# A change to a kernel

A Trainium2 kernel in raw Bass. Each change is traced through the code before it is run; then its result is given, and at the end why.

## The inputs

From the reference program:

~~~python
D_MODEL = 1024
BATCH = 1
SEQ = 512
DEPTH = 2
CHUNK = 64
Q_BLOCK = 128
HEAD_DIM = 64
HEADS_FOX = 6
HEADS_SB = 5
HEADS_DSA = 5
IDX_HEADS = 8
IDX_DIM = 64
DSA_TOPK_MAX = 256
D_FF = 4 * D_MODEL
PLE_DIM = 256
ROPE_THETA = 10000.0
LN_EPS = 1e-5
N_BRANCH = 3
NEG = -1e30
DEEPNORM_ALPHA = (2 * DEPTH) ** 0.25
DEEPNORM_BETA = (8 * DEPTH) ** -0.25
W_FOX = HEADS_FOX * HEAD_DIM
W_SB = HEADS_SB * HEAD_DIM
W_DSA = HEADS_DSA * HEAD_DIM
IN_SPLITS = (W_FOX, W_FOX, W_FOX, HEADS_FOX,
             W_SB, W_SB, W_SB,
             W_DSA, HEAD_DIM, HEAD_DIM,
             IDX_HEADS * IDX_DIM, IDX_DIM, IDX_HEADS,
             N_BRANCH * D_MODEL)
C_IN = sum(IN_SPLITS)
D_NSA = 512
D_LRU = 512
D_CONV = 512
D_MIX = D_NSA + D_LRU + D_CONV
N_HEADS = D_NSA // HEAD_DIM
N_KV = 2
N_REP = N_HEADS // N_KV
KV_W = N_KV * HEAD_DIM
L_CMP = 32
S_CMP = 16
CMP_HIDDEN = 256
L_SLC = 64
K_SEL = 16
WINDOW = 512
LRU_BLOCKS = 8
LRU_BLOCK_W = D_LRU // LRU_BLOCKS
LRU_CONV = 4
def setup_inputs(seed=0):
    out = dict(first_inputs(seed))
    for name, value in second_inputs(seed + 1).items():
        if name != "x":
            out[name + "_2"] = value
    return out
def setup_inputs(seed=0):
    import zlib
    import numpy as np
    out = dict(_drawn_inputs(seed))
    spreads = {}
    factors = {'b_forget': 2.748,
     'norm_g_2': 3.154,
     'b_gate_2': 22.011,
     'cmp_pos_2': 8.0,
     'lru_b_a_2': 25.983,
     'lru_b_i_2': 8.0,
     'conv_dw_b_2': 5.063,
     'conv_ln_g_2': 8.0,
     'conv_ln_b_2': 8.0,
     'final_g_2': 8.051,
     'lru_conv_b_2': 2.795}
    for name, (base, spread) in spreads.items():
        noise = np.random.default_rng([zlib.crc32(name.encode()), seed]).standard_normal(out[name].shape)
        drawn = base * np.exp(spread * noise) if base else spread * noise
        out[name] = __import__('jax').numpy.asarray(drawn.astype(out[name].dtype))
    for name, factor in factors.items():
        out[name] = (out[name] * factor).astype(out[name].dtype)
    return out
~~~

## The kernel

This version passes the check below. Parts that the changes do not touch are left out, as marked.

~~~python
from contextlib import ExitStack
import math
import numpy as np
import concourse.bass as bass
from concourse import mybir
F32 = mybir.dt.float32
F32R = mybir.dt.float32r
BF16 = mybir.dt.bfloat16
I32 = mybir.dt.int32
ALU = mybir.AluOpType
ACT = mybir.ActivationFunctionType
AX = mybir.AxisListType.X
P = 128
SEQ = 512
D = 1024
# ... lines 16 to 59 left out
CONV_K, LRU_K = 31, 4
UC_W, UP_W = CONV_K - 1 + SEQ, LRU_K - 1 + SEQ
# ... lines 62 to 65 left out
PB_DW, PB_DWB, PB_LNG, PB_LNB, PB_POS, PB_N = 41, 165, 169, 173, 177, 209
# ... lines 67 to 69 left out
def plan(nc, ctx):
    S = Plan()
    S.nc = nc
# ... lines 73 to 77 left out
    S.raw = [at(f"w_raw{s}", [P, W], F32, 4 * s) for s in range(SLOTS)]
    S.wh = [at(f"w_hi{s}", [P, W], F32R, 16 + 4 * s) for s in range(SLOTS)]
    S.wl = [at(f"w_lo{s}", [P, W], F32R, 32 + 4 * s) for s in range(SLOTS)]
    S.xh = at("x_hi", [P, KT * SEQ], F32R, 48)
    S.xl = at("x_lo", [P, KT * SEQ], F32R, 64)
    S.gates = at("gates", [P, 3 * KT * SEQ], F32, 80)
    S.ml = at("merged_lo", [P, KT * SEQ], F32R, 80)
    S.plep = at("ple_proj", [P, KT * SEQ], F32, 80)
    S.qkv = at("proj", [P, A_NPROJ * SEQ], F32, 96)
    S.t = at("ln_in", [P, KT * SEQ], F32, 96)
    S.yacc = at("ffn_sum", [P, KT * SEQ], F32, 96)
    S.praw = at("p_raw", [P, 2 * SEQ], F32, 112)
    S.ph = at("p_hi", [P, 2 * SEQ], F32R, 116)
    S.pl = at("p_lo", [P, 2 * SEQ], F32R, 120)
    S.r = [at(f"idx_relu{e}", [P, SEQ], F32, 96 + 2 * e) for e in range(2)]
    S.sacc = at("idx_sum", [P, 9 * P], F32, 100)
    S.nz = [at(f"neg_abs{e}", [P, n], F32, kb) for e, n, kb in ((0, 3 * P, WK + 16.5), (1, SEQ, 128))]
    S.score = at("idx_score", [P, 9 * P], F32, 140)
    S.dmask = at("sparse_mask", [P, 9 * P], BF16, 144.5)
    S.rh = at("rhs_hi", [P, KT * SEQ], F32R, 130)
    S.rl = at("rhs_lo", [P, KT * SEQ], F32R, 146)
    S.vt = at("v_tok", [P, QB * A_NVT * P], F32, 148)
    S.otok = at("o_tok", [P, QB * D], F32, 162)
    S.mh = at("merged_hi", [P, KT * SEQ], F32R, 162)
    S.cos = at("cos", [P, SEQ], F32, 178)
    S.sin = at("sin", [P, SEQ], F32, 180)
    S.con = at("constants", [P, C_N], F32, 182)
    S.ones = at("ones", [P, P], F32, 185.75)
    S.negones = at("neg_ones", [P, P], F32, 186.25)
    S.idb = at("ident_bf", [P, P], BF16, 186.75)
    S.causb = at("causal_bf", [P, P], BF16, 187)
    S.strictb = at("strict_bf", [P, P], BF16, 187.25)
    S.chunkb = at("chunk_bf", [P, P], BF16, 187.5)
    S.wk = [at(f"work{n}", [P, SEQ], F32, WK + 2 * n) for n in range(8)]
    S.sp = at("softplus_sum", [P, 11 * P], F32, WK + 6)
    S.stk_w = at("stick_weights", [P, 10 * P], F32, WK + 11.5)
    S.c = at("log_f_sum", [P, SEQ], F32, WK + 16)
# ... lines 115 to 118 left out
    S.prmA = small("params_a", DEPTH * PA_N)
    S.cur = small("params_cur", PA_N)
    S.nm = [small(f"neg_max{e}", 1) for e in range(4)]
    S.rs = [small(f"row_sum{e}", 1) for e in range(4)]
    S.rinv = [small(f"row_inv{e}", 1) for e in range(2)]
    S.top = [small(f"top8_{b}", 8) for b in range(3)]
    S.tick = small("tick", 32)
    S.eps = small("ln_eps", 1)
    S.res = at("residual", [P, KT * SEQ], F32, 80)
    S.q = at("b_q", [P, 4 * SEQ], F32, 96)
    S.kv = {n: at(f"b_{n}", [P, SEQ], F32, 104 + 2 * i) for i, n in enumerate(("kc", "ks", "kw", "vc", "vs", "vw", "gl"))}
    S.vbd = at("cmp_values", [P, 2 * 4 * HD], F32, 104)
    S.vtok = {"s": at("b_vs_tok", [P, SEQ], F32, 174.75), "w": at("b_vw_tok", [P, SEQ], F32, 112)}
    S.gate = at("b_gate_tok", [P, QB * 3 * B_HEADS], F32, 116)
    S.cmx, S.csum = (at(f"cmp_{n}", [P, QB * B_HEADS], F32, 116.5 + d) for n, d in (("max", 0), ("sum", 0.25)))
    S.mnh, S.mnl = at("nsa_hi", [P, 4 * SEQ], F32R, 96), at("nsa_lo", [P, 4 * SEQ], F32R, 104)
    S.zl, S.zc, S.zn = (at(f"silu_z_{n}", [P, 4 * SEQ], F32, 118 + 8 * i) for i, n in enumerate(("lru", "conv", "nsa")))
    S.uc = at("glu_out", [P, 4 * UC_W], F32, 142)
    S.ls = at("lru_tanh", [P, 4 * SEQ], F32, 142)
    S.ot2 = at("b_o_tok", [P, QB * 512], F32, 142)
    S.cacc = at("conv_sum", [P, 4 * SEQ], F32, 150.5)
    S.up = at("lru_in", [P, 4 * UP_W], F32, 158.5)
    S.la = at("lru_log_a", [P, 4 * SEQ], F32, 158.5)
    S.xc = at("lru_conv", [P, 4 * SEQ], F32, 166.75)
    S.xch, S.xcl = at("lru_conv_hi", [P, 4 * SEQ], F32R, 142), at("lru_conv_lo", [P, 4 * SEQ], F32R, 158.5)
    S.hkh, S.hkl = (at(f"cmp_hid_k_{n}", [P, 2 * NB2], F32R, 176.75 + d) for n, d in (("hi", 0), ("lo", 0.5)))
    S.kcb = at("cmp_keys", [P, HD], F32, 177.75)
    S.blk = [at(f"cmp_blocks_{n}", [P, 16 * NB2], F32, WK + 4 * i) for i, n in enumerate("kv")]
    S.lri, S.lrt = at("lru_i", [P, 4 * SEQ], F32, 48), at("lru_tmp", [P, 4 * SEQ], F32, 64)
    S.lnsq = [S.kv["vc"], S.kv["vw"]]
    S.hvh, S.hvl = (at(f"cmp_hid_v_{n}", [P, SEQ], F32R, WK + 2 * i) for i, n in ((1, "hi"), (2, "lo")))
    S.pos = at("positions", [P, SEQ], I32, WK + 8)
    S.prmB = at("params_b", [P, SEQ], F32, WK + 16)
    S.cmask = small("cmp_mask", QB * 32)
    S.curB = small("params_b_cur", PB_N)
    S.lam = [small(f"lam{n}", 4) for n in range(5)]
    S.rg = [small(f"gate_inv{e}", 1) for e in range(2)]
    S.eps2, S.halfpi, S.tiny = small("rms_eps", 1), small("half_pi", 1), small("tiny", 1)
    S.ps = [nc.alloc_psum_tensor(f"bank{n}", [P, SEQ], F32) for n in range(8)]
    S.X = S.ps[4:]
    def sem(name):
        return ctx.enter_context(nc.semaphore(name))
    def ring(name):
        return [sem(f"{name}{s}") for s in range(SLOTS)]
    S.raw_landed, S.hi_ready, S.lo_ready = ring("raw_landed"), ring("hi_ready"), ring("lo_ready")
    S.unit_done, S.bank_free = ring("unit_done"), ring("bank_free")
    S.sem = sem
    S.con_landed = sem("con_landed")
    S.x_ready = sem("x_ready")
    S.scaled = sem("scaled")
    S.rot_ready = sem("rot_ready")
    S.rope_done = sem("rope_done")
    S.vt_ready = sem("vt_ready")
    S.vt_done = sem("vt_done")
    S.logf_in = sem("logf_in")
    S.logf_out = sem("logf_out")
    S.idx_ready = sem("idx_ready")
    S.relu_done = sem("relu_done")
    S.idx_acc = sem("idx_acc")
    S.mask_ready = sem("mask_ready")
    S.fox_staged = sem("fox_staged")
    S.fox_aug = sem("fox_aug")
    S.s_staged = sem("s_staged")
    S.d_staged = sem("d_staged")
    S.stk_z = sem("stk_z")
    S.stk_na = sem("stk_na")
    S.stk_ln = sem("stk_ln")
    S.stk_sp = sem("stk_sp")
    S.stk_c = sem("stk_c")
    S.stk_a = sem("stk_a")
    S.stk_o = sem("stk_o")
    S.stk_oev = sem("stk_oev")
    S.ot_ready = sem("ot_ready")
    S.ot_hi = sem("ot_hi")
    S.ot_done = sem("ot_done")
    S.merge_x = sem("merge_x")
    S.merge_done = sem("merge_done")
    S.t_ready = sem("t_ready")
    S.ln_mean = sem("ln_mean")
    S.ln_d = sem("ln_d")
    S.ln_sq = sem("ln_sq")
    S.ln_var = sem("ln_var")
    S.ln_std = sem("ln_std")
    S.ln_y = sem("ln_y")
    S.ln_hi = sem("ln_hi")
    S.ffn_act = sem("ffn_act")
    S.ffn_h = sem("ffn_h")
    S.p_landed = sem("p_landed")
    S.p_ready = sem("p_ready")
    S.y_ready = sem("y_ready")
    S.out_done = sem("out_done")
    S.pb_landed = sem("pb_landed")
    S.ang_ready = sem("ang_ready")
    S.tab_ready = sem("tab_ready")
    S.res_ready = sem("res_ready")
    S.rms_sq = sem("rms_sq")
    S.rms_var = sem("rms_var")
    S.rms_std = sem("rms_std")
    S.rms_y = sem("rms_y")
    S.rms_hi = sem("rms_hi")
    S.lam_in = sem("lam_in")
    S.lam_out = sem("lam_out")
    S.glu_done = sem("glu_done")
    S.bvt_ready = sem("bvt_ready")
    S.bvt_done = sem("bvt_done")
    S.gl_done = sem("gl_done")
    S.gate_tanh = sem("gate_tanh")
    S.q0_zero = sem("q0_zero")
    S.b_rot_ready = sem("b_rot_ready")
    S.b_rope_done = sem("b_rope_done")
    S.xc_split = sem("xc_split")
    S.lru_ready = sem("lru_ready")
    S.lru_gate = sem("lru_gate")
    S.nla_ready = sem("nla_ready")
    S.a_ready = sem("a_ready")
    S.b2_ready = sem("b2_ready")
    S.beta_ready = sem("beta_ready")
    S.lru_scanned, S.lru_done = sem("lru_scanned"), sem("lru_done")
    S.blk_raw = [sem(f"blk_raw_{n}") for n in "kv"]
    S.blk_ready = sem("blk_ready")
    S.hid_act = sem("hid_act")
    S.hid_turned = sem("hid_turned")
    S.hid_split = sem("hid_split")
    S.kcb_ready = sem("kcb_ready")
    S.vbd_ready = sem("vbd_ready")
    S.cs_ready = sem("cs_ready")
    S.cexp_in = sem("cexp_in")
    S.cexp_out = sem("cexp_out")
    S.cp_ready = sem("cp_ready")
    S.cpt_ready = sem("cpt_ready")
    S.cpt_copied = sem("cpt_copied")
# ... lines 250 to 255 stand in the diff
    S.cl_var = sem("cl_var")
    S.cl_std = sem("cl_std")
    S.cl_y = sem("cl_y")
    S.cl_hi = sem("cl_hi")
    S.un_ready = sem("un_ready")
    S.first_out, S.first_added = sem("first_out"), sem("first_added")
    S.mc_y = sem("mc_y")
    S.mc_hi = sem("mc_hi")
    S.mc_ready = sem("mc_ready")
    S.q_staged = sem("q_staged")
    S.q_zero = sem("q_zero")
    S.bt_ready = sem("bt_ready")
    S.mn_y = sem("mn_y")
    S.mn_hi = sem("mn_hi")
    S.mn_ready = sem("mn_ready")
    S.y_done = sem("y_done")
    S.nsa = SoftmaxSems(sem, "nsa")
    S.fox = SoftmaxSems(sem, "fox")
    S.dsa = SoftmaxSems(sem, "dsa")
    return S
class SoftmaxSems:
    def __init__(self, sem, stage):
        self.s = sem(f"{stage}_scores")
        self.max = sem(f"{stage}_max")
        self.p = sem(f"{stage}_probs")
        self.pt = sem(f"{stage}_turned")
        self.ptc = [sem(f"{stage}_turned_copied_{n}") for n in ("even", "odd")]
        self.o = sem(f"{stage}_out_ready")
        self.out = sem(f"{stage}_out_used")
class Step:
    def __init__(self, b, qk, v, norm, scale=None, ready=()):
        self.b = b
        self.ready = ready
        self.qk = qk
        self.v = v
        self.norm = norm
        self.scale = scale
def cols(t, j, n=SEQ, w=None):
    w = n if w is None else w
    return t[:, j * n:j * n + w] if isinstance(j, int) else t[:, bass.ds(j * n, w)]
def pe_unit(S, pe, u, g, out, rh, rl, ready=None, n0=0):
    s = u % SLOTS
    pe.wait_ge(S.lo_ready[s], g + 1)
    pe.wait_ge(S.bank_free[s], g + 1)
    for k in range(KT):
        if ready:
            pe.wait_ge(ready, n0 + k + 1)
        pe_tile(S, s, k, out, rh, rl, k, k == 0, k == KT - 1)
    return S.last
def pe_tile(S, s, w, out, rh, rl, k, first, last, lo=0, hi=P):
    nc = S.nc
    wh, wl = (t[s][lo:hi, w * P:(w + 1) * P] for t in (S.wh, S.wl))
    xh, xl = (t[lo:hi, k * SEQ:(k + 1) * SEQ] if isinstance(k, int) else t[lo:hi, bass.ds(k * SEQ, SEQ)] for t in (rh, rl))
    nc.tensor.matmul(out, wh, xh, start=first, stop=False)
    nc.tensor.matmul(out, wh, xl, start=False, stop=False)
    S.last = nc.tensor.matmul(out, wl, xh, start=False, stop=last)
def act_split(S, act, u, g):
    s = u % SLOTS
    act.wait_ge(S.raw_landed[s], 16 * (g + 2))
    S.nc.scalar.activation(S.wh[s][:, :], S.raw[s][:, :], ACT.Copy).then_inc(S.hi_ready[s], 1)
def sp_stream(S, sp, w_dram, groups):
    for s in range(SLOTS):
        sp.dma_start(S.raw[s][:, :], w_dram[s]).then_inc(S.raw_landed[s], 16)
    with sp.Fori(1, groups) as g:
        for s in range(SLOTS):
            sp.wait_ge(S.lo_ready[s], g)
            src = w_dram[bass.ds(g * SLOTS + s, 1), :, :].rearrange("a p n -> (a p) n")
# ... lines 323 to 357 left out
def attn_pe(S, pe, Z, n0, steps, ident, fill=None):
# ... lines 359 to 363 left out
        for sem, count in steps[n].ready:
# ... lines 365 to 369 left out
    def turn(n):
# ... lines 371 to 374 left out
        for k in range(steps[n].b + 1):
            m = nc.tensor.transpose(o[:, k * P:(k + 1) * P], S.wk[4 + n % 2][:, k * P:(k + 1) * P], ident)
# ... lines 377 to 402 left out
def attn_act(S, act, Z, n0, steps, after=None):
# ... lines 404 to 415 left out
    for n in range(N):
        if n % 2:
            attn_copy_turned(S, Z, act, lambda o, i: nc.scalar.activation(o, i, ACT.Copy), n0, n, steps)
# ... lines 419 to 422 left out
def attn_dve(S, dve, Z, n0, steps, after=None):
# ... lines 424 to 463 left out
def cols2(t, c0, i, stride, w):
    return t[:, c0 + i * stride:c0 + i * stride + w] if isinstance(i, int) else t[:, bass.ds(i * stride + c0, w)]
# ... lines 466 to 494 left out
def stk_pe(S, pe, n0, h0, heads, fill=None):
# ... lines 496 to 537 left out
def stk_act(S, act, n0, heads, after=None):
# ... lines 539 to 556 left out
def stk_dve(S, dve, n0, h0, outs, between=None):
# ... lines 558 to 594 left out
def otok_head(S, h0, i):
    v = S.otok[:, :].rearrange("p (b d) -> p b d", b=QB)
    c = h0 * HD
    return v[:, :, c:c + HD] if isinstance(i, int) else v[:, :, bass.ds(i * 2 * HD + c, HD)]
def stk_v(S, col, i):
    return lambda kt: cols2(S.vt, kt * A_NVT * P + col, i, 2 * HD, HD)
# ... lines 601 to 615 left out
def ln_act(S, act, n0, t, g, b, between=None):
# ... lines 617 to 651 left out
def GA(L, u, i=0):
# ... lines 653 to 665 left out
def a_tensor(S, pe):
    nc = S.nc
    ident = S.con[:, C_ID:C_ID + P]
    with pe.Fori(0, DEPTH) as L:
# ... lines 670 to 677 left out
        for v in range(A_NVT):
            if v >= 2:
                pe.wait_ge(S.vt_done, L * A_NVT + v - 1)
            for t in range(QB):
                m = nc.tensor.transpose(S.X[2 + v % 2][:, t * P:(t + 1) * P],
                                        S.qkv[:, A_VT[v] * SEQ + t * P:A_VT[v] * SEQ + (t + 1) * P], ident)
# ... lines 684 to 703 left out
        with pe.Fori(0, 3) as i:
            pe.wait_ge(S.relu_done, (L + 1) * 24)
            attn_pe(S, pe, S.fox, (L * 3 + i) * 8, fox_steps(S, L, i), ident,
# ... lines 707 to 716 left out
        with pe.Fori(0, 2) as i:
# ... lines 718 to 720 left out
            attn_pe(S, pe, S.dsa, L * 20 + i * 8, dsa_pair(S, i), ident)
        attn_pe(S, pe, S.dsa, L * 20 + 16, dsa_last(S), ident)
        pe.wait_ge(S.dsa.out, (L + 1) * 20 + 2)
        for k in range(KT):
            if k >= 4:
                pe.wait_ge(S.ot_done, L * KT + k - 3)
            for b in range(QB):
                m = nc.tensor.transpose(S.X[k % 4][:, b * P:(b + 1) * P],
                                        S.otok[:, b * D + k * P:b * D + (k + 1) * P], ident)
# ... lines 730 to 783 left out
def a_scalar(S, act, p_dram):
# ... lines 785 to 790 left out
    for s in range(SLOTS):
        act.wait_ge(S.raw_landed[s], 16)
        nc.scalar.activation(S.wh[s][:, :], S.raw[s][:, :], ACT.Copy).then_inc(S.hi_ready[s], 1)
    with act.Fori(0, DEPTH) as L:
        G = lambda u, i=0: L * A_GROUPS + u // SLOTS + i
        with act.Fori(0, 6) as i:
            for u in range(SLOTS):
                take(u, G(u, i), cols(S.qkv, i * SLOTS + u), ACT.Copy)
        for u in (24, 25):
            take(u, G(u), cols(S.qkv, u), ACT.Copy)
        vt = S.vt[:, :].rearrange("p (t c) -> p t c", t=QB)
        for v in range(A_NVT):
            act.wait_ge(S.vt_ready, L * A_NVT + v + 1)
            nc.scalar.activation(vt[:, :, v * P:(v + 1) * P], S.X[2 + v % 2][:, :].rearrange("p (t c) -> p t c", t=QB),
                                 ACT.Copy).then_inc(S.vt_done, 1)
# ... lines 806 to 811 left out
        def gate_take(i, first, j):
            u = A_GATE + first + j
            take(u, G(u, i), cols(S.gates, i * SLOTS + first + j), ACT.Copy, 2)
# ... lines 815 to 825 left out
        def fox_stage(e, i):
            src = S.qkv[64 * e:64 * e + 64, :]
            for t, u in ((e, A_FQ), (2 + e, A_FK)):
                nc.scalar.activation(S.wk[t][0:64, :], cols2(src, u * SEQ, i, SEQ, SEQ), ACT.Copy).then_inc(S.fox_staged, 1)
# ... lines 830 to 843 left out
        with act.Fori(0, 2) as i:
            act.wait_ge(S.stk_oev, L * 5 + i * 2 + 1)
            nc.scalar.activation(S.wk[2][:, :], cols(S.qkv, i + A_SK), ACT.Copy).then_inc(S.s_staged, 1)
            for e in range(2):
                r = slice(64 * e, 64 * e + 64)
                nc.scalar.activation(S.wk[e][r, :], cols2(S.qkv[r, :], A_SQ * SEQ, i, SEQ, SEQ), ACT.Copy).then_inc(S.s_staged, 1)
# ... lines 850 to 852 left out
        with act.Fori(0, 2) as i:
            act.wait_ge(S.stk_oev, L * 5 + 6)
            for e in range(2):
                r = slice(64 * e, 64 * e + 64)
                nc.scalar.activation(S.wk[e][r, :], cols2(S.qkv[r, :], A_DQ * SEQ, i, SEQ, SEQ), ACT.Copy).then_inc(S.d_staged, 1)
            attn_act(S, act, S.dsa, L * 20 + i * 8, dsa_pair(S, i))
        attn_act(S, act, S.dsa, L * 20 + 16, dsa_last(S))
        for k in range(KT):
            act.wait_ge(S.ot_ready, L * KT + k + 1)
            nc.scalar.activation(S.rh[:, k * SEQ:(k + 1) * SEQ], S.X[k % 4][:, :], ACT.Copy).then_inc(S.ot_hi, 1)
# ... lines 863 to 872 left out
        act.dma_start(S.praw[:, :], p_dram[bass.ds(L, 1), :, :].rearrange("a p n -> (a p) n")).then_inc(S.p_landed, 16)
# ... lines 874 to 877 left out
        def ple_take(d):
# ... lines 879 to 881 left out
            for o in range(4):
                m = nc.scalar.activation(cols(S.plep, 4 * d + o), S.ps[o][:, :], ACT.Copy)
# ... lines 884 to 1069 left out
def GB(L, u, i=0):
    return DEPTH * A_GROUPS + L * B_GROUPS + u // SLOTS + i
def seq(t, j):
    return t[:, j * SEQ:(j + 1) * SEQ]
# ... lines 1074 to 1085 left out
def rms_act(S, act, n0):
    rms_root(S, act, n0)
    for j in range(KT):
        act.wait_ge(S.rms_y, n0 * KT + j + 1)
        S.nc.scalar.activation(seq(S.xh, j), S.wk[4 + j % 4][:, :], ACT.Copy).then_inc(S.rms_hi, 1)
def rms_dve(S, dve, n0):
# ... lines 1092 to 1095 left out
    for j in range(KT + 2):
        if j < KT:
            nc.vector.scalar_tensor_tensor(out=S.wk[4 + j % 4][:, :], in0=seq(S.res, j), scalar=S.curB[:, PB_G + j:PB_G + j + 1],
                                           in1=S.wk[3][:, :], op0=ALU.mult, op1=ALU.mult).then_inc(S.rms_y, 1)
        if j >= 2:
            q = j - 2
            dve.wait_ge(S.rms_hi, n0 * KT + q + 1)
            nc.vector.tensor_tensor(seq(S.xl, q), S.wk[4 + q % 4][:, :], seq(S.xh, q).bitcast(F32),
                                    ALU.subtract).then_inc(S.x_ready, 1)
            dve.drain()
def partner(S, u):
    s = u % SLOTS
    return S.ps[s - 2] if u < B_OUTL else S.X[(0, 2, 3, 0)[s]]
def pairs_pe(S, pe, L, u, rh, rl, k0, ready=None, n0=0):
    s = u % SLOTS
    pe.wait_ge(S.lo_ready[s], GB(L, u) + 1)
    pe.wait_ge(S.bank_free[s], GB(L, u) + 1)
    if u == B_OUTN + 3:
        pe.wait_ge(S.bank_free[0], GB(L, B_OUTN) + 2)
    for o, bank in ((0, S.ps[s]), (1, partner(S, u))):
        for k in range(4):
            if ready:
                pe.wait_ge(ready, n0 + k + 1)
            pe_tile(S, s, 4 * o + k, bank[:, :], rh, rl, k0 + k, k == 0, k == 3)
    S.last.then_inc(S.unit_done[s], 1)
def nsa_steps(S, L, i):
    steps = []
    for tt in range(2):
        staged = ((S.q_staged, L * 10 + i * 4 + 2 * tt + 2),)
        for src, k, br in (("s", S.kv["ks"], 1), ("w", S.kv["kw"], 2)):
            for e in range(2):
                for b in range(QB):
                    w = (b + 1) * P
                    qk = [(S.wk[2 * tt + e][:, b * P:w], k[:, 0:w], 0, w),
                          (S.idb[:, :], S.causb[:, :], b * P, P)]
                    def v(kt, src=src, e=e):
                        return S.vtok[src][:, kt * P + e * HD:kt * P + (e + 1) * HD]
                    def scale(n, b=b, e=e, br=br, tt=tt):
                        gate = cols2(S.gate, b * 3 * B_HEADS + e * 12 + tt * 3 + br, i, 6, 1)
                        S.nc.vector.tensor_scalar(S.rg[n % 2][:, :], S.rinv[n % 2][:, :], gate, None, ALU.mult)
                    def norm(n, b=b, e=e, tt=tt):
                        o = cols2(S.ot2, b * 512 + e * 256 + tt * HD, i, 2 * HD, HD)
                        S.nc.vector.scalar_tensor_tensor(out=o, in0=out_of(S, n), scalar=S.rg[n % 2][:, :], in1=o,
                                                         op0=ALU.mult, op1=ALU.add).then_inc(S.nsa.out, 1)
                    steps.append(Step(b, qk, v, norm, scale, () if b or e or br == 2 else staged))
    return steps
def out_fill(S, pe, L, i, n):
    j, k = divmod(n, KT)
    o, kk = divmod(k, 4)
    g = GB(L, B_OUTL, i)
    if k == 0:
        pe.wait_ge(S.lo_ready[j], g + 1)
        pe.wait_ge(S.first_added, L * 8 + i * 4 + j + 1)
    if k == 4:
        pe.wait_ge(S.bank_free[(j - 1) % SLOTS], g + 2 if j else g + 1)
    pe_tile(S, j, k, S.ps[o][:, :], S.xh, S.xl, i * 4 + kk, kk == 0, kk == 3)
    if k == 3:
        S.last.then_inc(S.first_out, 1)
    if k == KT - 1:
        S.last.then_inc(S.unit_done[j], 1)
def out_add(S, dve, L, i, j, o):
    if o == 0:
        dve.wait_ge(S.first_out, L * 8 + i * 4 + j + 1)
    else:
        dve.wait_ge(S.unit_done[j], GB(L, B_OUTL, i) + 1)
    r = seq(S.res, 2 * j + o)
    S.nc.vector.tensor_tensor(r, r, S.ps[o][:, :], ALU.add).then_inc(S.bank_free[j] if o else S.first_added, 1)
# ... lines 1163 to 1169 stand in the diff
    for j in range(KT):
        rms_pe(S, pe, 0, j)
    with pe.Fori(0, DEPTH) as L:
        with pe.Fori(0, 5) as i:
            for u in range(SLOTS):
                pe_unit(S, pe, u, GB(L, u, i), S.ps[u][:, :], S.xh, S.xl, None if u else S.x_ready,
                        KT * (1 + 2 * DEPTH) + L * KT).then_inc(S.unit_done[u], 1)
# ... lines 1177 to 1190 stand in the diff
            for n in range(max(0, 2 * (x - ROPE_AT)), max(0, min(NROPE, 2 * (x - ROPE_AT) + 2))):
                if n >= 2:
# ... lines 1193 to 1200 stand in the diff
                mm.then_inc(S.cl_mean, 1)
            u = B_ZL + x
            pe_unit(S, pe, u, GB(L, u), S.ps[u % SLOTS][:, :], S.xh, S.xl).then_inc(S.unit_done[u % SLOTS], 1)
        s = B_BD % SLOTS
        for u in range(B_BD - SLOTS, B_BD):
            pe.wait_ge(S.bank_free[u % SLOTS], GB(L, u) + 2)
        pe.wait_ge(S.lo_ready[s], GB(L, B_BD) + 1)
        pe.wait_ge(S.xc_split, L + 1)
        for t in range(4):
            if t >= 2:
                pe.wait_ge(S.lru_gate, L * 4 + t - 1)
            for d in range(2):
                pe_tile(S, s, 2 * t + d, S.ps[2 * (t % 2) + d][:, :], S.xch, S.xcl, t, True, True)
            S.last.then_inc(S.lru_ready if t < 3 else S.unit_done[s], 1)
        pe.wait_ge(S.b_rope_done, (L + 1) * NROPE)
        for kv in range(2):
            pe.wait_ge(S.blk_ready, L * 2 + kv + 1)
            for q in range(4):
                u = B_CMP1 + 4 * kv + q
                s = u % SLOTS
                if kv == 0 and q == 2:
                    pe.wait_ge(S.lru_gate, L * 4 + 4)
                    for t in range(4):
                        pe.wait_ge(S.cl_sq, L * 4 + t + 1)
                        nc.tensor.matmul(S.ps[1][:, :], S.ones[:, :], S.lnsq[t % 2][:, :], start=(t == 0), stop=(t == 3)).then_inc(S.cl_var, 1)
                pe.wait_ge(S.lo_ready[s], GB(L, u) + 1)
                for k in range(4):
                    lp = 4 * q + k
                    c = (4 + 2 * kv) * SEQ + lp * NB2
                    wh, wl = (t[s][:, k * 256:(k + 1) * 256] for t in (S.wh, S.wl))
                    bh, bl = (t[:, c:c + NB2] for t in (S.xh, S.xl))
                    out = S.X[kv][0:NB2, 0:256]
                    nc.tensor.matmul(out, bh, wh, start=(lp == 0), stop=False)
                    nc.tensor.matmul(out, bl, wh, start=False, stop=False)
                    mm = nc.tensor.matmul(out, bh, wl, start=False, stop=(lp == 15))
                mm.then_inc(S.unit_done[s], 1)
        pe.wait_ge(S.bvt_done, L * 2 + 2)
        pe.wait_ge(S.cl_d, L * 4 + 4)
        for kv in range(2):
            pe.wait_ge(S.hid_act, L * 2 + kv + 1)
            for m in range(2):
                mm = nc.tensor.matmul(S.X[2 + kv][:, m * HD:m * HD + NB2],
                                      S.wk[0][0:NB2, kv * 256 + m * P:kv * 256 + (m + 1) * P], ident[0:NB2, 0:NB2],
                                      start=True, stop=True, skip_group_check=True)
            mm.then_inc(S.hid_turned, 1)
        s = B_CMP2 % SLOTS
        pe.wait_ge(S.lo_ready[s], GB(L, B_CMP2) + 1)
        pe.wait_ge(S.bvt_done, L * 2 + 2)
        pe.wait_ge(S.gl_done, L + 1)
        pe.wait_ge(S.hid_split, L * 2 + 1)
        for m in range(2):
            wh, wl = (t[s][:, m * P:(m + 1) * P] for t in (S.wh, S.wl))
            bh, bl = (t[:, m * NB2:(m + 1) * NB2] for t in (S.hkh, S.hkl))
            for i, (a, b) in enumerate(((wh, bh), (wh, bl), (wl, bh))):
                mm = nc.tensor.matmul(S.X[2][:, P:P + NB2], a, b, start=(m == 0 and i == 0), stop=(m == 1 and i == 2),
                                      skip_group_check=True)
        mm.then_inc(S.unit_done[s], 1)
        s = (B_CMP2 + 1) % SLOTS
        pe.wait_ge(S.lo_ready[s], GB(L, B_CMP2 + 1) + 1)
        pe.wait_ge(S.hid_split, L * 2 + 2)
        for g in range(2):
            for m in range(2):
                wh, wl = (t[s][:, m * P:m * P + HD] for t in (S.wh, S.wl))
                bh, bl = (t[:, (2 * m + g) * P:(2 * m + g + 1) * P] for t in (S.hvh, S.hvl))
                for i, (a, b) in enumerate(((bh, wh), (bh, wl), (bl, wh))):
                    mm = nc.tensor.matmul(S.X[3][:, P + g * HD:P + (g + 1) * HD], a, b, start=(m == 0 and i == 0),
                                          stop=(m == 1 and i == 2), skip_group_check=True)
# ... lines 1268 to 1279 left out
        for h in range(2):
            pe.wait_ge(S.cp_ready, L * 2 + h + 1)
            for k in range(4):
                mm = nc.tensor.transpose(S.X[2 + h][:, k * P:(k + 1) * P], S.wk[4 + h][:, k * P:(k + 1) * P], ident)
# ... lines 1284 to 1291 left out
                                      S.vbd[:, g * 256:(g + 1) * 256], start=True, stop=True, skip_group_check=True)
            mm.then_inc(S.oc_ready, 1)
        with pe.Fori(0, 2) as i:
            pe.wait_ge(S.lru_done, L + 1)
            pe.wait_ge(S.oc_done, L * 4 + 4)
            pe.wait_ge(S.mc_y, L * 4 + 4)
            pe.wait_ge(S.mc_ready, L * 4 + i * 4 + 1)
            pe.wait_ge(S.q_zero, L + 1)
            attn_pe(S, pe, S.nsa, L * 64 + i * 32, nsa_steps(S, L, i), ident,
                    lambda n, half: half and out_fill(S, pe, L, i, n))
        pe.wait_ge(S.nsa.out, (L + 1) * 64 + 2)
        for k in range(4):
            for b in range(QB):
                mm = nc.tensor.transpose(S.X[k][:, b * P:(b + 1) * P], S.ot2[:, b * 512 + k * P:b * 512 + (k + 1) * P], ident)
            mm.then_inc(S.bt_ready, 1)
        for j in range(4):
            pairs_pe(S, pe, L, B_OUTN + j, S.mnh, S.mnl, 0, None if j else S.mn_ready, L * 4)
            for x in range(2 * j - 2, 2 * j):
                if x >= 0:
                    rms_pe(S, pe, L + 1, x)
        rms_pe(S, pe, L + 1, KT - 2)
        rms_pe(S, pe, L + 1, KT - 1)
def b_scalar(S, act, T):
    nc = S.nc
    def take(L, u, i, out, func, **kw):
        s = u % SLOTS
        act.wait_ge(S.unit_done[s], GB(L, u, i) + 1)
        nc.scalar.activation(out, S.ps[s][:, :], func, **kw).then_inc(S.bank_free[s], 1)
        act_split(S, act, u, GB(L, u, i))
    def used(L, u, i=0):
        act.wait_ge(S.unit_done[u % SLOTS], GB(L, u, i) + 1)
        act_split(S, act, u, GB(L, u, i))
    act.dma_start(S.prmB[:, :], T["prm_b"]).then_inc(S.pb_landed, 16)
    for j in range(KT):
        rms_square(S, act, 0, j)
    with act.Fori(0, DEPTH) as L:
        rms_act(S, act, L)
        act.wait_ge(S.x_ready, KT * (2 + 2 * DEPTH) + L * KT)
        act.dma_start(S.pos[:, :], T["pos"].to_broadcast([P, SEQ])).then_inc(S.pb_landed, 16)
        act.wait_ge(S.lam_in, L + 1)
        nc.scalar.activation(S.lam[0][:, :], S.lam[0][:, :], ACT.Exp).then_inc(S.lam_out, 1)
        for j in range(SLOTS):
            c = j * UC_W + CONV_K - 1
            take(L, B_GA + j, 0, S.uc[:, c:c + SEQ], ACT.Copy, scale=0.5)
        act.wait_ge(S.ang_ready, L + 1)
        nc.scalar.activation(S.sin[:, :], S.wk[0][:, :], ACT.Sin)
        nc.scalar.activation(S.cos[:, :], S.wk[1][:, :], ACT.Sin, scale=-1.0, bias=S.halfpi[:, :]).then_inc(S.tab_ready, 1)
        for j in range(SLOTS):
            if j >= 2:
                act.wait_ge(S.glu_done, L * 4 + j - 1)
            take(L, B_GB + j, 0, S.wk[6 + j % 2][:, :], ACT.Tanh, scale=0.5)
        for j in range(SLOTS):
            c = j * UP_W + LRU_K - 1
            take(L, B_U + j, 0, S.up[:, c:c + SEQ], ACT.Copy)
        for j, name in enumerate(("kc", "ks", "kw", "vc", "vs", "vw")):
            take(L, B_KV + j, 0, S.kv[name][:, :], ACT.Copy)
        take(L, B_G, 0, S.kv["gl"][:, :], ACT.Tanh, scale=0.5, bias=S.curB[:, PB_BG:PB_BG + 1])
        for j in range(SLOTS):
            take(L, B_Q + j, 0, seq(S.q, j), ACT.Copy, scale=HD ** -0.5)
        def cut_blocks(kv, name):
            for g in range(2):
                for l2 in range(2):
                    src = S.kv[name][64 * g:64 * g + 64, :]
                    o = S.blk[kv][64 * l2:64 * l2 + 64, :].rearrange("p (a g n) -> p a g n", a=16, g=2)[:, :, g, :]
                    for half in range(2):
                        i = src[:, 16 * half:16 * half + 16 * NBLK].rearrange("p (n a l) -> p a n l", a=8, l=2)[:, :, :, l2]
                        m = nc.scalar.activation(o[:, 8 * half:8 * half + 8, :], i, ACT.Copy)
            m.then_inc(S.blk_raw[kv], 1)
# ... lines 1360 to 1372 stand in the diff
                cut_blocks(0, "kc")
        for t in range(4):
            if t < 3:
                act.wait_ge(S.lru_ready, L * 3 + t + 1)
            else:
                act.wait_ge(S.unit_done[B_BD % SLOTS], GB(L, B_BD) + 1)
            nc.scalar.activation(seq(S.la, t), S.ps[2 * (t % 2)][:, :], ACT.Tanh, scale=0.5, bias=S.curB[:, PB_BA + t:PB_BA + t + 1])
            nc.scalar.activation(seq(S.lri, t), S.ps[2 * (t % 2) + 1][:, :], ACT.Tanh, scale=0.5,
                                 bias=S.curB[:, PB_BI + t:PB_BI + t + 1]).then_inc(S.lru_gate, 1)
        used(L, B_BD)
        for t in range(4):
            act.wait_ge(S.cl_d, L * 4 + t + 1)
            if t >= 2:
                act.wait_ge(S.cl_var, L * 4 + t - 1)
            nc.scalar.activation(S.lnsq[t % 2][:, :], seq(S.cacc, t), ACT.Square).then_inc(S.cl_sq, 1)
        act.wait_ge(S.nla_ready, L + 1)
        nc.scalar.activation(S.ls[:, :], S.la[:, :], ACT.Tanh)
        act.drain()
        nc.scalar.activation(S.la[:, :], S.la[:, :], ACT.Exp, scale=-1.0).then_inc(S.a_ready, 1)
        def hidden(kv):
            act.wait_ge(S.unit_done[(B_CMP1 + 3) % SLOTS], GB(L, B_CMP1 + 4 * kv + 3) + 1)
            nc.scalar.activation(S.wk[0][0:NB2, kv * 256:(kv + 1) * 256], S.X[kv][0:NB2, 0:256], ACT.Silu).then_inc(S.hid_act, 1)
        act.wait_ge(S.cl_var, L * 4 + 4)
        nc.scalar.activation(S.wk[3][:, :], S.ps[1][:, :], ACT.Sqrt, scale=2.0, bias=S.eps2[:, :]).then_inc(S.cl_std, 1)
        used(L, B_CMP1)
        used(L, B_CMP1 + 1)
        act.wait_ge(S.b2_ready, L + 1)
        nc.scalar.activation(S.ls[:, :], S.ls[:, :], ACT.Sqrt, bias=S.tiny[:, :]).then_inc(S.beta_ready, 1)
        used(L, B_CMP1 + 2)
        hidden(0)
        for u in range(3, 7):
            used(L, B_CMP1 + u)
        hidden(1)
        used(L, B_CMP1 + 7)
        for t in range(4):
            act.wait_ge(S.cl_y, L * 4 + t + 1)
            nc.scalar.activation(seq(S.cacc, t), seq(S.cacc, t), ACT.Silu)
            act.drain()
            nc.scalar.activation(seq(S.xh, 4 + t), seq(S.cacc, t), ACT.Copy).then_inc(S.cl_hi, 1)
        used(L, B_CMP2)
        used(L, B_CMP2 + 1)
        for h in range(2):
            act.wait_ge(S.cexp_in, L * 2 + h + 1)
            nc.scalar.activation(S.wk[4 + h][:, :], S.wk[4 + h][:, :], ACT.Exp).then_inc(S.cexp_out, 1)
        for h in range(2):
            act.wait_ge(S.cpt_ready, L * 2 + h + 1)
            nc.scalar.activation(S.wk[6 + h][:, :], S.X[2 + h][:, :], ACT.Copy).then_inc(S.cpt_copied, 1)
        def nsa_stage(tt, i):
            for e in range(2):
                r = slice(64 * e, 64 * e + 64)
                q = S.q[r, tt * SEQ:(tt + 1) * SEQ] if isinstance(i, int) else S.q[r, bass.ds(i * 2 * SEQ + tt * SEQ, SEQ)]
                nc.scalar.activation(S.wk[2 * tt + e][r, :], q, ACT.Copy).then_inc(S.q_staged, 1)
        def nsa_after(n, i):
            if n == 2:
                nsa_stage(1, i)
            if n == 20:
                nsa_stage(0, 1 - i)
            if n and n % KT == 0:
                used(L, B_OUTL + n // KT - 1, i)
        nsa_stage(0, 0)
        used(L, B_PW2)
        used(L, B_PW2 + 1)
        for t in range(4):
            act.wait_ge(S.mc_y, L * 4 + t + 1)
            nc.scalar.activation(seq(S.xh, 4 + t), seq(S.zc, t), ACT.Copy).then_inc(S.mc_hi, 1)
        with act.Fori(0, 2) as i:
            attn_act(S, act, S.nsa, L * 64 + i * 32, nsa_steps(S, L, i),
                     lambda n: nsa_after(n, i))
            used(L, B_OUTL + 3, i)
        for k in range(4):
            act.wait_ge(S.mn_y, L * 4 + k + 1)
            nc.scalar.activation(seq(S.mnh, k), seq(S.zn, k), ACT.Copy).then_inc(S.mn_hi, 1)
# ... lines 1445 to 1449 left out
def free_bank(S, dve, u):
    s = u % SLOTS
    S.nc.vector.memset(S.tick[:, 24 + s:25 + s], 0.0).then_inc(S.bank_free[s], 1)
def b_rope_tables(S, dve, L):
    nc = S.nc
    ang, k, r = S.wk[2][:, :], S.wk[3][:, :], S.wk[0][:, :]
    two_pi = (6.25, 0.033203125, 2 * math.pi - 6.25 - 0.033203125)
    magic = 1.5 * 2.0 ** 23
    dve.wait_ge(S.pb_landed, 16 * (L + 2))
    nc.vector.tensor_copy(ang, S.pos[:, :])
    dve.drain()
    nc.vector.tensor_scalar(ang, ang, S.prmB[:, PB_INV:PB_INV + 1], None, ALU.mult)
    dve.drain()
    nc.vector.tensor_scalar(k, ang, 1 / (2 * math.pi), magic, ALU.mult, ALU.add)
    dve.drain()
    nc.vector.tensor_scalar(k, k, magic, None, ALU.subtract)
    dve.drain()
    nc.vector.scalar_tensor_tensor(out=r, in0=k, scalar=-two_pi[0], in1=ang, op0=ALU.mult, op1=ALU.add)
    for part in two_pi[1:]:
        dve.drain()
        nc.vector.scalar_tensor_tensor(out=r, in0=k, scalar=-part, in1=r, op0=ALU.mult, op1=ALU.add)
    dve.drain()
    nc.vector.tensor_scalar(r, r, 3.1415925, -3.1415925, ALU.min, ALU.max)
    dve.drain()
    nc.vector.scalar_tensor_tensor(out=S.wk[1][:, :], in0=r, scalar=-1.0, in1=r, op0=ALU.mult, op1=ALU.max).then_inc(S.ang_ready, 1)
def b_softplus(S, dve, L):
    nc = S.nc
    e, y, y2, p, m = (t[:, :] for t in S.lam)
    lam = S.curB[:, PB_LAM:PB_LAM + 4]
    dve.wait_ge(S.lam_out, L + 1)
    nc.vector.tensor_scalar(y, e, 2.0, None, ALU.add)
    dve.drain()
    nc.vector.reciprocal(y, y)
    dve.drain()
    nc.vector.tensor_tensor(y, y, e, ALU.mult)
    dve.drain()
    nc.vector.tensor_tensor(y2, y, y, ALU.mult)
    dve.drain()
    nc.vector.tensor_scalar(p, y2, 1 / 15, None, ALU.mult)
    for k in range(13, 1, -2):
        dve.drain()
        nc.vector.scalar_tensor_tensor(out=p, in0=p, scalar=1 / k, in1=y2, op0=ALU.add, op1=ALU.mult)
    dve.drain()
    nc.vector.scalar_tensor_tensor(out=p, in0=p, scalar=1.0, in1=y, op0=ALU.add, op1=ALU.mult)
    nc.vector.tensor_scalar(m, lam, -4.0, 0.0, ALU.mult, ALU.max)
    dve.drain()
    nc.vector.scalar_tensor_tensor(out=lam, in0=p, scalar=8.0, in1=m, op0=ALU.mult, op1=ALU.add)
    dve.drain()
def b_vector(S, dve):
    nc = S.nc
    col = lambda c: S.curB[:, c:c + 1]
    stt = nc.vector.scalar_tensor_tensor
    dve.drain()
    for j in range(KT):
        nc.vector.tensor_tensor(seq(S.res, j), seq(S.xh, j).bitcast(F32), seq(S.xl, j).bitcast(F32),
                                ALU.add).then_inc(S.res_ready, 1)
    dve.wait_ge(S.pb_landed, 16)
    with dve.Fori(0, DEPTH) as L:
        nc.vector.tensor_copy(S.curB[:, :], cols(S.prmB, L, PB_N))
        for t, w, pad in ((S.uc, UC_W, CONV_K - 1), (S.up, UP_W, LRU_K - 1)):
            for j in range(4):
                nc.vector.memset(t[:, j * w:j * w + pad], 0.0)
        dve.drain()
        half = S.curB[:, PB_BG:PB_LAM]
        nc.vector.tensor_scalar(half, half, 0.5, None, ALU.mult)
        lam = S.curB[:, PB_LAM:PB_LAM + 4]
        stt(out=S.lam[0][:, :], in0=lam, scalar=-1.0, in1=lam, op0=ALU.mult, op1=ALU.min).then_inc(S.lam_in, 1)
        rms_dve(S, dve, L)
        b_rope_tables(S, dve, L)
        b_softplus(S, dve, L)
        for j in range(4):
            u = B_GB + j
# ... lines 1522 to 1527 stand in the diff
                if k == 0:
                    dve.wait_ge(S.bank_free[t], GB(L, B_U + t) + 2)
                    nc.vector.tensor_scalar(o, src, w, col(PB_LCB + t), ALU.mult, ALU.add)
# ... lines 1531 to 1551 stand in the diff
            nc.vector.tensor_tensor(a, t, S.cos[:, :], ALU.mult)
            dve.wait_ge(S.b_rot_ready, L * NROPE + n + 1)
            nc.vector.tensor_tensor(b, S.X[n % 2][:, :], S.sin[:, :], ALU.mult)
            dve.drain()
            nc.vector.tensor_tensor(t, a, b, ALU.add).then_inc(S.b_rope_done, 1)
        dve.wait_ge(S.cl_mean, L + 1)
        for t in range(4):
            stt(out=seq(S.cacc, t), in0=S.X[2][:, :], scalar=-2.0, in1=seq(S.cacc, t), op0=ALU.mult, op1=ALU.add).then_inc(S.cl_d, 1)
        dve.wait_ge(S.unit_done[(B_BD - 1) % SLOTS], GB(L, B_BD - 1) + 1)
        for kv in range(2):
            dve.wait_ge(S.blk_raw[kv], L + 1)
            t = S.blk[kv][:, :].rearrange("p (a n) -> p a n", a=16)
            pos = S.curB[:, PB_POS + 16 * kv:PB_POS + 16 * kv + 16]
            c = (4 + 2 * kv) * SEQ
            bh, bl = S.xh[:, c:c + 16 * NB2], S.xl[:, c:c + 16 * NB2]
            nc.vector.tensor_tensor(t, t, pos.unsqueeze(2).to_broadcast([P, 16, NB2]), ALU.add)
            dve.drain()
            nc.vector.tensor_copy(bh, S.blk[kv][:, :])
            dve.drain()
            nc.vector.tensor_tensor(bl, S.blk[kv][:, :], bh.bitcast(F32), ALU.subtract).then_inc(S.blk_ready, 1)
        dve.wait_ge(S.lru_gate, L * 4 + 4)
        free_bank(S, dve, B_BD)
        for t in range(4):
            m = nc.vector.tensor_scalar(seq(S.la, t), seq(S.la, t), 1.0, col(PB_LAM + t), ALU.add, ALU.mult)
        m.then_inc(S.nla_ready, 1)
        stt(out=S.lri[:, :], in0=S.lri[:, :], scalar=1.0, in1=S.xc[:, :], op0=ALU.add, op1=ALU.mult)
        nc.vector.memset(S.kcb[:, :], 0.0)
        nc.vector.memset(S.vbd[:, :], 0.0)
        dve.drain()
        def split_hidden(kv):
            dve.wait_ge(S.hid_turned, L * 2 + kv + 1)
            for u in range(4):
                free_bank(S, dve, B_CMP1 + 4 * kv + u)
            h = S.X[2 + kv][:, 0:2 * HD].rearrange("p (m n) -> p m n", m=2)[:, :, 0:NB2]
            if kv == 0:
                hh, hl = (t[:, :].rearrange("p (m n) -> p m n", m=2) for t in (S.hkh, S.hkl))
                nc.vector.tensor_copy(hh, h)
                dve.drain()
                nc.vector.tensor_tensor(hl, h, hh.bitcast(F32), ALU.subtract).then_inc(S.hid_split, 1)
            else:
                nc.vector.memset(S.hvh[:, :].bitcast(F32), 0.0)
                nc.vector.memset(S.hvl[:, :].bitcast(F32), 0.0)
                dve.drain()
                rep = lambda x, i: x[:, i * P:(i + 1) * P].rearrange("p (j n) -> p j n", j=4)[:, :, 0:NBLK]
                one = lambda i: h[:, i // 2, (i % 2) * NBLK:(i % 2 + 1) * NBLK].unsqueeze(1).to_broadcast([P, 4, NBLK])
                for i in range(4):
                    nc.vector.tensor_copy(rep(S.hvh, i), one(i))
                dve.drain()
                for i in range(4):
                    m = nc.vector.tensor_tensor(rep(S.hvl, i), one(i), rep(S.hvh, i).bitcast(F32), ALU.subtract)
                m.then_inc(S.hid_split, 1)
        dve.wait_ge(S.a_ready, L + 1)
        nc.vector.tensor_tensor(S.lrt[:, :], S.la[:, :], S.la[:, :], ALU.mult)
        dve.drain()
        stt(out=S.ls[:, :], in0=S.lrt[:, :], scalar=1.0, in1=S.ls[:, :], op0=ALU.add, op1=ALU.mult).then_inc(S.b2_ready, 1)
        dve.wait_ge(S.cl_std, L + 1)
        nc.vector.reciprocal(S.wk[3][:, :], S.wk[3][:, :])
        dve.drain()
        for t in range(4):
            nc.vector.tensor_tensor(seq(S.cacc, t), seq(S.cacc, t), S.wk[3][:, :], ALU.mult)
        dve.drain()
        for t in range(4):
            nc.vector.tensor_scalar(seq(S.cacc, t), seq(S.cacc, t), col(PB_LNG + t), col(PB_LNB + t),
                                    ALU.mult, ALU.add).then_inc(S.cl_y, 1)
        split_hidden(0)
        split_hidden(1)
        dve.wait_ge(S.beta_ready, L + 1)
        stt(out=S.lri[:, :], in0=S.lri[:, :], scalar=0.5, in1=S.ls[:, :], op0=ALU.mult, op1=ALU.mult)
# ... lines 1620 to 1649 left out
        for t in range(4):
            dve.wait_ge(S.cl_hi, L * 4 + t + 1)
            nc.vector.tensor_tensor(seq(S.xl, 4 + t), seq(S.cacc, t), seq(S.xh, 4 + t).bitcast(F32), ALU.subtract).then_inc(S.un_ready, 1)
# ... lines 1653 to 1702 left out
    for j in range(KT):
        stt(out=seq(S.res, j), in0=seq(S.res, j), scalar=S.prmB[:, PB_FINAL + j:PB_FINAL + j + 1], in1=S.wk[3][:, :],
            op0=ALU.mult, op1=ALU.mult).then_inc(S.y_done, 1)
def prime(S, dve, sems):
    for n, sm in enumerate([sm for sm, times in sems for _ in range(times)]):
        S.nc.vector.memset(S.tick[:, n:n + 1], 0.0).then_inc(sm, 1)
# ... lines 1709 to 1713 left out
    prime(S, dve, [(b, 1) for b in S.bank_free] + [(S.stk_oev, 1), (S.first_added, 1), (S.mc_ready, 1), (S.merge_x, 2), (S.ffn_h, 2), (S.y_ready, 2),
                                                   (S.fox.out, 2), (S.dsa.out, 2), (S.nsa.out, 2)])
# ... lines 1716 to 1783 left out
def units_b(a, l):
# ... lines 1785 to 1787 left out
    q, kc, vc, ks, vs, kw, vw, gl, zn, ul, zl, ga, gb, zc = (w[:, at[n]:at[n + 1]] for n in range(14))
    q = q.reshape(D, 2, B_REP, HD).transpose(0, 2, 1, 3).reshape(D, 512)
    gl = np.concatenate([gl, np.zeros((D, P - 24), w.dtype)], axis=1)
    plain = units_of(np.concatenate([ga, gb, ul, kc, ks, kw, vc, vs, vw, gl, q, zl, zc, zn], axis=1))
# ... lines 1792 to 1797 left out
    c1 = [w1[kv, q * 4 * P:(q + 1) * 4 * P].reshape(4, P, 256).transpose(1, 0, 2).reshape(P, KT * P) for kv in range(2) for q in range(4)]
# ... lines 1799 to 1811 left out
def params_b(a):
# ... lines 1813 to 1815 left out
    for l in range(DEPTH):
# ... lines 1817 to 1819 left out
        for at, name in ((PB_BA, "lru_b_a_2"), (PB_BI, "lru_b_i_2"), (PB_LAM, "lru_lam_2"), (PB_LCB, "lru_conv_b_2"),
                         (PB_DWB, "conv_dw_b_2"), (PB_LNG, "conv_ln_g_2"), (PB_LNB, "conv_ln_b_2")):
            c[:, at:at + 4] = tiles(a[name][l], 4)
        c[:, PB_LCW:PB_LCW + 16] = np.asarray(a["lru_conv_w_2"][l]).reshape(LRU_K, 4, P).transpose(2, 1, 0).reshape(P, -1)
        c[:, PB_DW:PB_DW + 4 * CONV_K] = np.asarray(a["conv_dw_w_2"][l]).reshape(CONV_K, 4, P).transpose(2, 1, 0).reshape(P, -1)
# ... lines 1825 to 1881 left out
~~~

## The check

Each version is built for the chip and then run in the instruction-level simulator with its race detector on. The run must end, and the outputs must be finite and agree with the reference within bounds. A version can fail by a data race, a semaphore race, a deadlock, NaN or inf, wrong values, a read of memory that it has not written, or a refusal by the build. The simulator fills memory that was never written with NaN and refuses most reads of bytes that still belong to an earlier tile.

## Change 1, to the kernel above

~~~diff
--- before.py
+++ after.py
@@ -250,6 +250,7 @@
     S.oc_ready = sem("oc_ready")
     S.oc_done = sem("oc_done")
     S.dw_done, S.xc_hi = sem("dw_done"), sem("xc_hi")
+    S.lc_done = sem("lc_done")
     S.cl_mean = sem("cl_mean")
     S.cl_d = sem("cl_d")
     S.cl_sq = sem("cl_sq")
@@ -1163,7 +1164,9 @@
 def rope_tiles(S):
     return [S.kv[n][:, :] for n in ("kc", "ks", "kw")] + [seq(S.q, t) for t in range(4)]
 NROPE = 7
-ROPE_AT = 8
+VT_AT = 3
+ROPE_AT = 5
+MEAN_AT = 9
 def b_tensor(S, pe):
     nc = S.nc
     ident = S.con[:, C_ID:C_ID + P]
@@ -1177,14 +1180,16 @@
         for u in range(20, B_ZL):
             pe_unit(S, pe, u, GB(L, u), S.ps[u % SLOTS][:, :], S.xh, S.xl).then_inc(S.unit_done[u % SLOTS], 1)
         for x in range(12):
-            if x == 0:
+            if x == VT_AT:
                 pe.wait_ge(S.bank_free[B_G % SLOTS], GB(L, B_G) + 2)
-            if x == 2:
+                pe.wait_ge(S.dw_done, L + 1)
+            if x == VT_AT + 2:
                 pe.wait_ge(S.bvt_done, L * 2 + 1)
-            if x < 3:
+            if VT_AT <= x < VT_AT + 3:
+                v = x - VT_AT
                 for t in range(QB):
-                    m = nc.tensor.transpose(S.X[2 + x % 2][:, t * P:(t + 1) * P],
-                                            S.kv[("vs", "vw", "gl")[x]][:, t * P:(t + 1) * P], ident)
+                    m = nc.tensor.transpose(S.X[2 + v % 2][:, t * P:(t + 1) * P],
+                                            S.kv[("vs", "vw", "gl")[v]][:, t * P:(t + 1) * P], ident)
                 m.then_inc(S.bvt_ready, 1)
             if x == ROPE_AT:
                 pe.wait_ge(S.bank_free[(B_Q + 3) % SLOTS], GB(L, B_Q + 3) + 2)
@@ -1193,8 +1198,7 @@
                     pe.wait_ge(S.b_rope_done, L * NROPE + n - 1)
                 nc.tensor.matmul(S.X[n % 2][:, :], S.con[:, C_ROT:C_ROT + P], rope_tiles(S)[n], start=True,
                                  stop=True).then_inc(S.b_rot_ready, 1)
-            if x == 11:
-                pe.wait_ge(S.dw_done, L + 1)
+            if x == MEAN_AT:
                 pe.wait_ge(S.gl_done, L + 1)
                 for t in range(4):
                     mm = nc.tensor.matmul(S.X[2][:, :], S.ones[:, :], seq(S.cacc, t), start=(t == 0), stop=(t == 3))
@@ -1360,13 +1364,14 @@
         for x in range(12):
             z = (S.zl, S.zc, S.zn)[x // 4]
             take(L, B_ZL + x, 0, seq(z, x % 4), ACT.Silu)
-            if x < 2:
-                act.wait_ge(S.bvt_ready, L * 3 + x + 1)
-                nc.scalar.activation(S.vtok["sw"[x]][:, :], S.X[2 + x][:, :], ACT.Copy).then_inc(S.bvt_done, 1)
+            if VT_AT <= x < VT_AT + 2:
+                v = x - VT_AT
+                act.wait_ge(S.bvt_ready, L * 3 + v + 1)
+                nc.scalar.activation(S.vtok["sw"[v]][:, :], S.X[2 + v][:, :], ACT.Copy).then_inc(S.bvt_done, 1)
             if x == 5:
                 cut_blocks(1, "vc")
             if x == 10:
-                act.wait_ge(S.dw_done, L + 1)
+                act.wait_ge(S.lc_done, L + 1)
                 nc.scalar.activation(S.xch[:, :], S.xc[:, :], ACT.Copy).then_inc(S.xc_hi, 1)
             if x == ROPE_AT + 1:
                 act.wait_ge(S.b_rope_done, L * NROPE + 1)
@@ -1522,6 +1527,27 @@
             dve.wait_ge(S.bank_free[u % SLOTS], GB(L, u) + 2)
             t = S.uc[:, j * UC_W + CONV_K - 1:(j + 1) * UC_W]
             stt(out=t, in0=S.wk[6 + j % 2][:, :], scalar=1.0, in1=t, op0=ALU.add, op1=ALU.mult).then_inc(S.glu_done, 1)
+        def tap(k, t, out):
+            stt(out=out, in0=S.uc[:, t * UC_W + k:t * UC_W + k + SEQ], scalar=col(PB_DW + t * CONV_K + k), in1=S.X[t][:, :],
+                op0=ALU.mult, op1=ALU.add)
+        for t in range(4):
+            nc.vector.tensor_scalar(S.X[t][:, :], S.uc[:, t * UC_W:t * UC_W + SEQ], col(PB_DW + t * CONV_K), col(PB_DWB + t),
+                                    ALU.mult, ALU.add)
+        dve.drain()
+        with dve.Fori(0, (CONV_K - 4) // 3) as i:
+            for k in range(1, 4):
+                for t in range(4):
+                    stt(out=S.X[t][:, :], in0=S.uc[:, bass.ds(i * 3 + (k + t * UC_W), SEQ)],
+                        scalar=S.curB[:, bass.ds(i * 3 + (k + PB_DW + t * CONV_K), 1)], in1=S.X[t][:, :], op0=ALU.mult, op1=ALU.add)
+                dve.drain()
+        for k in (CONV_K - 3, CONV_K - 2):
+            for t in range(4):
+                tap(k, t, S.X[t][:, :])
+            dve.drain()
+        for t in range(4):
+            tap(CONV_K - 1, t, seq(S.cacc, t))
+        dve.drain()
+        nc.vector.memset(S.tick[:, 28:29], 0.0).then_inc(S.dw_done, 1)
         for k in range(LRU_K):
             for t in range(4):
                 src, o, w = S.up[:, t * UP_W + k:t * UP_W + k + SEQ], seq(S.xc, t), col(PB_LCW + t * LRU_K + k)
@@ -1531,21 +1557,11 @@
                 else:
                     stt(out=o, in0=src, scalar=w, in1=o, op0=ALU.mult, op1=ALU.add)
             dve.drain()
-        for t in range(4):
-            nc.vector.tensor_scalar(seq(S.cacc, t), S.uc[:, t * UC_W:t * UC_W + SEQ], col(PB_DW + t * CONV_K), col(PB_DWB + t),
-                                    ALU.mult, ALU.add)
-        dve.drain()
-        with dve.Fori(0, (CONV_K - 1) // 3) as i:
-            for k in range(1, 4):
-                for t in range(4):
-                    stt(out=seq(S.cacc, t), in0=S.uc[:, bass.ds(i * 3 + (k + t * UC_W), SEQ)],
-                        scalar=S.curB[:, bass.ds(i * 3 + (k + PB_DW + t * CONV_K), 1)], in1=seq(S.cacc, t), op0=ALU.mult, op1=ALU.add)
-                dve.drain()
+        nc.vector.memset(S.tick[:, 29:30], 0.0).then_inc(S.lc_done, 1)
         dve.wait_ge(S.bvt_ready, L * 3 + 3)
         nc.vector.tensor_scalar(S.gate[:, :].rearrange("p (b c) -> p b c", b=QB),
                                 S.X[2][:, :].rearrange("p (b c) -> p b c", b=QB)[:, :, 0:3 * B_HEADS], 1.0, 0.5,
                                 ALU.add, ALU.mult).then_inc(S.gl_done, 1)
-        nc.vector.memset(S.tick[:, 28:29], 0.0).then_inc(S.dw_done, 1)
         dve.wait_ge(S.tab_ready, L + 1)
         for n, t in enumerate(rope_tiles(S)):
             a, b = S.wk[4 + n % 2][:, :], S.wk[6 + n % 2][:, :]
~~~

### Trace

1. The diff, hunk by hunk.
   - Semaphore `lc_done` is added.
   - Constants become `VT_AT = 3`, `ROPE_AT = 5` (was 8) and `MEAN_AT = 9`.
   - PE: the vs/vw/gl transposes into X[2], X[3], X[2] move from x = 0..2 to x = 3..5. They gain a wait on `dw_done`.
   - PE: the mean matmuls into X[2] move from x = 11 to x = 9. They lose their own `dw_done` wait and keep `gl_done`.
   - ACT: the vtok copies move to x = 3, 4. The xch copy at x = 10 waits on `lc_done`. The kc cut moves with `ROPE_AT + 1` to x = 6.
   - DVE: the 31-tap convolution moves ahead of the LRU convolution and accumulates in PSUM X[0..3], with the last tap into `cacc`. `dw_done` is raised after it, through tick column 28.
   - DVE: the old convolution and its `dw_done` are removed. `lc_done`, through tick column 29, follows the LRU taps.

2. Tap count. Tap 0 is the `tensor_scalar`. `(CONV_K - 4) // 3` = 27 // 3 = 9 trips: i=0 gives k = 1,2,3, i=4 gives 13,14,15, and i=8 gives 25,26,27. Then come 28 and 29, and `tap(CONV_K - 1, ...)` is 30. That makes 31 taps, each once. The widest read ends at column 30+512 = 542 = `UC_W` of its tile. Weights are at `PB_DW + t * 31 + k`, the same index as before. The sums are right.

3. Operand legality. Each `stt` has one PSUM input (`in1=S.X[t]`), one SBUF input and an SBUF pointer scalar. The Trainium skill's PSUM page allows VectorE at most one PSUM tensor input and 4-byte writes; all are F32. X[t] is [128, 512] F32, exactly 2 KiB, one bank. X[t] is first written by `tensor_scalar`, which reads only uc and curB, so no stale PSUM enters.

4. Could PE be in X[0..3] while DVE accumulates? Units through `B_ZL + x` write `S.ps[u % SLOTS]`, banks 0..3, while X is banks 4..7. The first X writes in this stretch are the transposes at x = 3, behind `pe.wait_ge(S.dw_done, L + 1)`. The rotations at x = 5 write X[0] and X[1] later on the same PE stream, after that wait. The rms bank lies in lines left out, but the new taps come after `rms_dve`, whose normalisation uses the finished root. The `dw_done` memset follows a drain, so the wait covers the taps' X accesses.

5. Does the mean still have its inputs? PE at x = 9 waits on `gl_done`, raised by DVE after the `cacc` tap, a drain and `dw_done`; PE also waited on `dw_done` at x = 3. X[2] holds the transposed gl until DVE reads it into `gate`, and that instruction is the one that increments `gl_done`. Closed.

6. Transpose ring. x=3 writes X[2], x=4 writes X[3], and x=5 waits `bvt_done >= L*2+1` and rewrites X[2]. ACT raises that at x = 3 after its take of unit 3, and PE issued unit 3 before x = 4. vtok["w"] is at 112 KiB, where vs lives; ACT writes it after `bvt_ready >= L*3+2`, so vs has been turned. `gate` at 116 overlays gl and is written after `bvt_ready >= L*3+3`. Order holds.

7. Deadlock? DVE's taps need only uc. `dw_done` therefore arrives, then the LRU taps wait on the `B_U` banks that ACT frees before its z takes. DVE then waits for the third `bvt_ready`, from PE at x = 5, which needs ACT at x = 3 only. Rotations fall as x=5: n=0,1; x=6: n=2,3; x=7: 4,5; x=8: 6. ACT at x = 6 waits for `b_rope_done` L*7+1, from DVE's n=0, whose rotation PE issued at x = 5. No cycle appears.

8. Overlays. xch starts at 142 KiB and covers uc (4*542*4 = 8672 bytes). ACT writes it behind `lc_done`, which follows both convolutions and a drain on DVE. blk_k covers work0 and work1, last read by ACT's Sin calls much earlier; blk_v covers work2 and work3 as before. `cacc` at 150.5 KiB starts past uc's end near 150.47. Closed.

9. The neighbour before the added block. The last instructions of the glu loop are `stt(out=t, ...).then_inc(S.glu_done, 1)`, with t the body of uc tile j. The next line to execute is now `nc.vector.tensor_scalar(S.X[t][:, :], S.uc[:, t * UC_W:t * UC_W + SEQ], ...)`. Is there a drain or a wait between? The hunk shows only `def tap` there. In the version before, the LRU taps stood here with `dve.drain()` after each k, so uc was complete before the convolution read it; moving the block removed four drains from this path.

10. Could earlier waits cover it? ACT's take of j=2 waits `glu_done >= L*4+1` and that of j=3 waits `>= L*4+2`. DVE's `bank_free` wait at j=2 thus implies tile 0 is complete, and at j=3 tile 1. Nothing implies tiles 2 and 3. DVE order is: stt j=2, wait, stt j=3, then `tensor_scalar` t=0, 1, 2, 3. t=2 reads tile 2 and t=3 reads tile 3 (columns 0..511 include the new columns 30..511), with no wait on `glu_done` and no drain. The first drain comes after all four reads.

11. Does the VectorE queue order them? The Trainium skill's Vector page says the pipeline flush does not make a same-engine read-after-write safe and that a semaphore is treated as needed; it also measured that one intervening DVE op removes staleness. Intervening ops do stand here: j=3, t=0 and t=1 before t=2, and three before t=3. Finite stale values are thus unlikely. The check, however, asks for ordering. The surrounding code drains even between rounds of four independent tiles, where three other instructions intervene; that is the same distance as here. This does not prove the detector's rule, but it points to it.

12. Weighing. Arithmetic, PE order, ACT copies, overlays and progress hold. The fault that remains is the undrained read of uc tiles 2 and 3 straight after the glu writes, present on every trip of L. The forecast is a data race reported by the detector on uc; the main doubt is whether the detector accepts order on one engine at that distance.

Verdict before the run: it fails with a data race (chance of passing: 23 in 100).

### Result

The version failed with a data race.

~~~text
RaceCondition: Single-core race (core 0)
READ(glu_out_141) without proper synchronization with prior op WRITE(glu_out_141) which is DVE instruction #1424, but this READ is only synchronized with DVE instructions through #1423.
Prior Instruction I-8359 : DVE TensorScalarPtr wait:S[bank_free2]>=R[DVE_tmp_8352] out=[dt.float32@glu_out_141_set+1114:[[2168, 128], [1, 512]]] in=[dt.float32@work6_99_set:[[512, 128], [1, 512]], 1, dt.float32@glu_out_141_set+1114:[[2168, 128], [1, 512]]] op0=AluOpType.add reverse0=False op1=AluOpType.mult reverse1=False apply_transpose=False is_tensor_scalar_addr=False is_scalar_tensor_tensor=True is_tensor_tensor_scan=False negate_second_output=False  update:S[glu_done]++1
Current Instruction I-8364 : DVE TensorScalarPtr out=[dt.float32@bank6_set:[[512, 128], [1, 512]]] in=[dt.float32@glu_out_141_set+1084:[[2168, 128], [1, 512]], dt.float32@params_b_cur_162_set+103:[[209, 128], [1, 1]], dt.float32@params_b_cur_162_set+167:[[209, 128], [1, 1]]] op0=AluOpType.mult reverse0=False op1=AluOpType.add reverse1=False apply_transpose=False is_tensor_scalar_addr=False is_scalar_tensor_tensor=False is_tensor_tensor_scan=False negate_second_output=False 
~~~

## Trying a fix

Steps 9 to 11 found this. `glu_out+1114` is 2*542+30, the body of tile 2, written by the `glu_done` `stt` at #1424; `+1084` is column 0 of that tile, read by the `tensor_scalar` into `bank6`, which is `S.X[2]`. Synchronisation reaches only #1423. One drain before tap 0 also covers tile 3.

~~~diff
--- before.py
+++ after.py
@@ -1528,4 +1528,5 @@
             t = S.uc[:, j * UC_W + CONV_K - 1:(j + 1) * UC_W]
             stt(out=t, in0=S.wk[6 + j % 2][:, :], scalar=1.0, in1=t, op0=ALU.add, op1=ALU.mult).then_inc(S.glu_done, 1)
+        dve.drain()
         def tap(k, t, out):
             stt(out=out, in0=S.uc[:, t * UC_W + k:t * UC_W + k + SEQ], scalar=col(PB_DW + t * CONV_K + k), in1=S.X[t][:, :],
~~~

The drain completes all four `stt` writes of the glu loop before any tap reads `S.uc`, so tiles 2 and 3 are covered on both trips of L. It touches no semaphore count and no space, and cannot block. The remaining risk is a second fault hidden behind this one, in the reuse of `S.X` across layers or in left-out lines; the printed waits on `dw_done`, `lc_done` and `gl_done` recount correctly. Chance of passing: 88 in 100.

The patched version passed the check.

The pass confirms that the added `dve.drain()` cures the fault in the simulator (the patched version was not run on a chip) and the check found no second fault behind it. It keeps the whole change and gives up only the overlap of the last glu writes with the first taps. By the same rule a `dve.wait_ge(S.glu_done, L * 4 + 4)` at the same place would also give the order; that was not run. The report for tile 3 was never seen on its own.

## Why change 1 failed

The rule, from the message and the drains in the code: a DVE read needs a drain or a semaphore after a DVE write of the same bytes. Before the change, the four LRU rounds gave that order, each ending in `dve.drain()`. The Trainium skill's Vector page measured that one intervening DVE op removes the staleness; three stand between here, so a chip would likely read correct data (not run).

The trace in hindsight. Steps 9 and 10 decided it: the four lost drains, and the count that leaves tiles 2 and 3 uncovered. The message bears out tile 2; tile 3 is not named.

Step 8 is false in "covers uc (4*542*4 = 8672 bytes)": xch is 4*512*4 = 8192 bytes, so it overlays only the first 8192. Its ordering through `lc_done` still holds.

Step 11 left open whether the detector accepts same-engine order with three instructions between; the result settles that it does not. The pass of the patched version, which adds only the drain, bears out in the simulator what steps 2 to 7 concluded. Step 4 noted that the rms bank rested on left-out lines.

To carry over. When a block of VectorE instructions is moved up to its producer, list the drains in the code it jumps over, and check which of the producer's writes a semaphore chain still covers.
